# A change to a kernel

A Trainium2 kernel in raw Bass. Each change is traced through the code before it is run; then its result is given, and at the end why.

## The inputs

From the reference program:

~~~python
D_MODEL = 1024
BATCH = 1
SEQ = 512
DEPTH = 2
CHUNK = 64
NORM_EPS = 1e-6
FFN_HALF = 0.5
D_FF = 2816
A_HEAD_DIM = 64
A_WIDTH = D_MODEL // 2
A_HEADS = A_WIDTH // A_HEAD_DIM
W_LORA = 64
A_LORA = 64
G_LORA = 128
GN_EPS = 64e-5
A_PROJ = 3 * A_WIDTH + W_LORA + A_LORA + G_LORA
A_SPLITS = (A_WIDTH, 2 * A_WIDTH, 3 * A_WIDTH, 3 * A_WIDTH + W_LORA,
            3 * A_WIDTH + W_LORA + A_LORA)
B_WIDTH = D_MODEL // 2
B_BLOCKS = 8
B_BLOCK_DIM = B_WIDTH // B_BLOCKS
CONV_WIDTH = 4
LRU_C = 8.0
IN_PROJ = A_PROJ + 2 * B_WIDTH
C_HEAD_DIM = 64
C_HEADS = D_MODEL // C_HEAD_DIM
C_WIDTH = C_HEADS * C_HEAD_DIM
Q_BLOCK = 128
HEAD_DIM = 64
A_GROUPS = 4
A_WIDTH_2 = A_GROUPS * HEAD_DIM
A_CHUNK = 128
B_HEADS = 4
B_WIDTH_2 = B_HEADS * HEAD_DIM
RET_CHUNK = 128
ROPE_BASE = 10000.0
C_HEADS_2 = 8
C_KV_HEADS = 2
C_WIDTH_2 = C_HEADS_2 * HEAD_DIM
C_KV_WIDTH = C_KV_HEADS * HEAD_DIM
CMP_BLOCK = 32
CMP_STRIDE = 16
SEL_BLOCK = 64
N_SEL = 8
WINDOW = 512
CONV_WIDTH_2 = 3
def setup_inputs(seed=0):
    out = dict(first_inputs(seed))
    for name, value in second_inputs(seed + 1).items():
        if name != "x":
            out[name + "_2"] = value
    return out
def setup_inputs(seed=0):
    import zlib
    import numpy as np
    out = dict(_drawn_inputs(seed))
    spreads = {}
    factors = {'l0_k_k': 3.532, 'l0_gate_a_b': 8.0, 'l0_gate_x_b': 8.0}
    for name, (base, spread) in spreads.items():
        noise = np.random.default_rng([zlib.crc32(name.encode()), seed]).standard_normal(out[name].shape)
        drawn = base * np.exp(spread * noise) if base else spread * noise
        out[name] = __import__('jax').numpy.asarray(drawn.astype(out[name].dtype))
    for name, factor in factors.items():
        out[name] = (out[name] * factor).astype(out[name].dtype)
    return out
~~~

## The kernel

This version passes the check below. Parts that the changes do not touch are left out, as marked.

~~~python
import numpy as np
import concourse.bass as bass
from concourse import mybir
from contextlib import ExitStack
F32 = mybir.dt.float32
F32R = mybir.dt.float32r
ALU = mybir.AluOpType
ACT = mybir.ActivationFunctionType
AX = mybir.AxisListType.X
T = 512
D = 1024
DFF = 2816
NF = 22
CH = 8
NRAW = 4
NSPL = 4
# ... lines 17 to 31 left out
    at, out = 0, {}
# ... lines 33 to 36 left out
PC, NPC = param_columns()
# ... lines 38 to 46 left out
def constants():
# ... lines 48 to 73 left out
    inv = np.power(np.float32(10000.0), -np.arange(half, dtype=np.float32) / np.float32(half)).astype(np.float32)
# ... lines 75 to 86 left out
    at, where, arr = 0, {}, []
# ... lines 88 to 96 left out
CHUNKS = [66, 30, 66, 66, 32, 66, 32, 66, 32, 66]
BASE = [sum(CHUNKS[:s]) for s in range(10)]
# ... lines 99 to 111 left out
    def wait_ge(self, *events):
        for event in events:
            if not self.table:
                continue
            name, count = self.table[event]
            if self.passed.get(name, 0) < count:
                self.passed[name] = count
                self.engine.wait_ge(self.handles[name], count)
class Ring:
    def __init__(self, buffers):
        self.buffers, self.ended, self.held = buffers, [()] * len(buffers), set()
        self.all, self.at, self.where, self.former = tuple(range(len(buffers))), {}, {}, {}
    def plan(self, name, *ended, hold=False, group=None):
        group = group or self.all
        at = self.at.get(group, 0)
        while group[at % len(group)] in self.held:
            at += 1
        i = group[at % len(group)]
        self.at[group] = at + 1
        self.where[name], self.former[name], self.ended[i] = i, self.ended[i], ended
        if hold:
            self.held.add(i)
# ... lines 134 to 145 left out
          4: [(0, 4), (1, 4), (2, 0), (3, 0)], 5: [(2, 1), (3, 1)], 6: [(2, 2), (3, 2)], 7: [(2, 3), (3, 3)],
          8: [(2, 4), (3, 4)]}
STEPS_INV, STEPS_CHUNK, STEPS_NORM = 14, 7, 5
# ... lines 149 to 156 stand in the diff
    for i in range(STEPS_NORM):
        yield "norm", 3, i
def out_order(kt, early):
    if not early:
        for m in range(8):
            for k in range(kt):
                yield m, k, k == 0, k == kt - 1
        return
    rest = [k for k in range(kt) if k not in early]
    for ks in (early, rest):
        for m in range(4):
            for k in ks:
                yield m, k, k == early[0], k == rest[-1]
    for m in range(4, 8):
        for k in range(kt):
            yield m, k, k == 0, k == kt - 1
# ... lines 173 to 194 left out
def build(nc, a, order, known):
    ctx = ExitStack()
    with ctx:
# ... lines 198 to 205 left out
        def place(name, cols, dt=F32, at=None):
            if at is None:
                at = cur[0]
                cur[0] += -(-cols * 4 // 32) * 32
            return nc.alloc_sbuf_tensor_at(name, [128, cols], dt, offset=at), at
# ... lines 211 to 217 stand in the diff
        AH, a_at = place("AH", NF * T, F32R)
        AL, _ = place("AL", NF * T, F32R)
        WK, _ = place("WK", 2 * NF * T, at=a_at)
        SCR, _ = place("SCR", 5 * T)
        ACC, _ = place("ACC", T)
        RS, _ = place("RS", T)
        ADA, _ = place("ADA", 1024)
        PCT, _ = place("PCT", NPC)
        CST, _ = place("CST", 3 * 128)
        MOD, _ = place("MOD", 96)
        SML, _ = place("SML", 48)
        LNM, _ = place("LNM", 48)
        Ya, _ = place("Ya", 8 * T, at=a_at)
        YLa, _ = place("YLa", 4 * T, at=h_at)
        YLb, _ = place("YLb", 4 * T, at=h_at + 8 * T * 4)
# ... lines 233 to 257 left out
        def wk(u, n=1):
            return WK[:, u * T:(u + n) * T]
# ... lines 260 to 273 left out
        small = WK[:, 38 * T + 480:38 * T + 800]
        rwkv = {"RM": ACC[:], "LW": [wk(26 + j) for j in range(4)], "R0": wk(26), "SA": wk(27), "KT": wk(28),
                "BT": wk(29), "MID": small[:, 0:16], "DD": small[:, 16:32], "DM": small[:, 32:48],
                "DE": small[:, 48:64], "S": small[:, 64:320], "LV": WK[:, 38 * T:38 * T + 480], "Y": [wk(12), RS[:]],
                "MX": {}, "KQ": [wk(36), SCR[:, 2 * T:3 * T]]}
# ... lines 279 to 287 stand in the diff
        def u8(x, rows=slice(0, 128), first=0, n=32):
            return x[rows].rearrange("p (u x) -> p u x", u=8)[:, :, first:first + n]
        lru_places = [{"M2": wk(26), "A": wk(27), "U": wk(12)}, {"M2": wk(28), "A": wk(29), "U": RS[:]}]
        Y0 = WK[:, 14 * T:22 * T]
        stick = {"SP": [[WK[:, 26 * T + 1280 * (2 * i + h):26 * T + 1280 * (2 * i + h + 1)] for h in range(2)]
# ... lines 293 to 295 left out
        Y1 = WK[:, 16 * T:24 * T]
        STAGES = [((2, 0), (3, 256)), ((1, 0),), ((0, 0),)]
        WIDTH, AT_SP = [384, 384, 512], [0, 384, 768]
        def hyb_places(s):
            sm = WK[:, 23 * T:23 * T + NSM2]
            H = {n: sm[:, o:o + n_] for n, (o, n_) in SM2.items()}
            C1 = WK[:, 34 * T:41 * T]
            w1 = 23 * T + SM2["w1k"][0]
            W0 = WK[:, 20 * T + 1120:23 * T]
            H.update(C1=C1, PERM=C1[:, 0:128], CAUS=C1[:, 128:256], COS=C1[:, 256:768], SIN=C1[:, 768:1280],
                     DEC=[C1[:, 1280 + 512 * i:1792 + 512 * i] for i in range(4)], CMPM=C1[:, 3328:3456],
                     CMPN=C1[:, 3456:3584], VAB=[wk(16 + c) for c in range(4)],
                     VSW=[WK[:, 20 * T + 280 * c:20 * T + 280 * c + 280] for c in range(4)],
                     VA=WK[:, 16 * T:20 * T].rearrange("p (c g d) -> p c g d", c=4, g=8)[:, :, 0:4, :],
# ... lines 310 to 318 left out
        def ahead_of(s, i):
            return BASE[s] + max(8, i + AHEAD)
# ... lines 321 to 335 left out
        ps = Ring([b for b in banks])
        scr = Ring([SCR[:, i * T:(i + 1) * T] for i in range(5)])
# ... lines 338 to 384 left out
        def plan_mix0():
# ... lines 386 to 415 left out
            def inverse(p, i):
                lv, pair = i // 2, (2 * p, 2 * p + 1)
                if i == 0:
                    for c in pair:
                        for hf in range(2):
                            ps.plan(("lt", c, hf), ("ltm", c, hf))
                    for hf in range(2):
                        ps.plan(("ld", p, hf), ("ldc", p, hf))
                elif i % 2 == 0:
                    for c in pair:
                        ps.plan(("nm", c, lv), ("nmc", c, lv))
                elif i > 1:
                    for c in pair:
                        ps.plan(("dd", c, lv), ("w", c, lv))
            def chunk(c, i):
                if i < 3:
                    for hf in range(2):
                        nm = ("MT", "RB", "RK")[i]
                        ps.plan((nm, c, hf), (nm + "m", c, hf))
# ... lines 435 to 445 left out
            def norm(c, i):
                if i == 0:
                    ps.plan(("fmean", c), ("fy", c))
                elif i == 1:
                    scr.plan(("fq", c), ("fn", c), group=(4,))
                    ps.plan(("fvar", c), ("fln", c))
# ... lines 452 to 469 stand in the diff
            plan_postnorm(s, BASE[s] + 22, 8)
        def plan_mix1():
# ... lines 472 to 474 left out
            for i in range(6, 16):
                ps.plan(("proj", s, i), ("qk", i))
                plan_chunk(BASE[s] + i)
# ... lines 478 to 480 left out
            def scores(n):
                for h in range(2):
                    ps.plan(("z", n, h), ("att", n, h), group=zs)
            scores(0)
            for half, group in ((0, (2, 3, 4, 5)), (1, (6, 7, 2, 3))):
                for c in range(4):
                    ps.plan(("vp", s, half, c), ("v", half, c), group=group)
# ... lines 488 to 598 left out
        def tensor_program(e):
# ... lines 600 to 678 left out
            def sum_of_squares(s):
                w.wait_ge(("xacc", s, 7), ("boot_pool",), ("cst",), *ps.before("xsum", s))
                e.matmul(ps["xsum", s][:], MEANM, ACC[:], start=True, stop=True).then_inc(pe_done.did(("xsum", s)))
# ... lines 682 to 690 left out
            def project_out(s, wname, kt, pairs, ready, begin=0, end=None):
                tail = []
                for m, k, first, last in list(out_order(kt, EARLY_OUT.get(s)))[begin:end]:
# ... lines 694 to 707 left out
                    if last and m == 4 and s >= HYB0:
                        w.wait_ge(("yacc", s, 3), *ps.before("yhalf", s))
                        e.matmul(ps["yhalf", s][:], MEANM, ACC[:], start=True, stop=True).then_inc(
# ... lines 711 to 759 left out
            def mix0(s):
# ... lines 761 to 798 left out
                def products(name, c, lt, rt):
                    cs = slice(128 * c, 128 * c + 128)
                    w.wait_ge(("prep_dd",), *ps.before(name, c, 0), *ps.before(name, c, 1))
# ... lines 802 to 807 left out
                LD, NM, TT, W_, T64 = inv["LD"], inv["NM"], inv["TT"], inv["W"], inv["T64"]
                def inverse(p, i):
                    lv, pair = i // 2, (2 * p, 2 * p + 1)
                    if i == 0:
                        for c in pair:
                            products("lt", c, AA, KK)
                        w.wait_ge(*ps.before("ld", p, 0), *ps.before("ld", p, 1))
                        for o, (lt, rt) in ((0, (AA, KK)), (256, (KK, AA))):
                            for c in pair:
                                for j in range(4):
                                    for r in range(4):
                                        cs, q = slice(128 * c + 32 * r, 128 * c + 32 * r + 32), o + 128 * (c % 2) + 32 * j
                                        for hf in range(2):
                                            p0 = 64 * hf
                                            mm = e.matmul(ps["ld", p, hf][32 * r:32 * r + 32, q:q + 32],
                                                          wk(lt[j])[p0:p0 + 64, cs], wk(rt[j])[p0:p0 + 64, cs],
                                                          start=True, stop=True, skip_group_check=True)
                        mm.then_inc(pe_done.did(("ld", p)))
                    elif i == 1:
# ... lines 827 to 839 stand in the diff
                                             T6[0:32, 64 * u:64 * u + 32], start=True, stop=True, skip_group_check=True)
                                    mm = e.matmul(b[96:128, us], TTc[64:96, 128 * u + 96:128 * u + 128], Wc[64:96, us],
                                                  start=True, stop=True, skip_group_check=True)
                                else:
                                    w.wait_ge(("t64",))
                                    mm = e.matmul(b[64:128, 64 * u:64 * u + 64], TTc[0:64, 128 * u + 64:128 * u + 128],
                                                  T6[0:64, 64 * u:64 * u + 64], start=True, stop=True,
                                                  skip_group_check=True)
# ... lines 848 to 854 stand in the diff
                                if lv < 5:
                                    for r in range(0, 128, 32):
                                        rs = slice(r, r + 32)
                                        e.matmul(b[rs, us], Wc[rs, ut], n[rs, us], start=True, stop=True,
                                                 skip_group_check=True)
                                    for r in range(0, 128, 32):
                                        rs = slice(r, r + 32)
                                        mm = e.matmul(b[rs, ut], n[rs, us], Wc[rs, ut], start=True, stop=True,
                                                      skip_group_check=True)
                                elif lv == 5:
                                    e.matmul(b[32:64, us], TTc[32:64, 128 * u + 32:128 * u + 64], n[32:64, us],
                                             start=True, stop=True, skip_group_check=True)
                                    for r in (0, 64):
                                        q = 128 * u + r + 32
                                        mm = e.matmul(b[r:r + 32, us], n[r + 32:r + 64, us],
                                                      TTc[r + 32:r + 64, q:q + 32], start=True, stop=True,
                                                      skip_group_check=True)
                                else:
                                    mm = e.matmul(b[0:64, 64 * u:64 * u + 64], T6[64:128, 64 * u:64 * u + 64],
                                                  TTc[64:128, 128 * u + 64:128 * u + 128], start=True, stop=True,
                                                  skip_group_check=True)
                            mm.then_inc(pe_done.did(("dd", c, lv)))
                def chunk(c, i):
# ... lines 878 to 946 left out
                def norm(c, i):
# ... lines 948 to 955 left out
                    elif i == 2:
                        w.wait_ge(("glo",), *ps.before("fg", c))
                        for j in range(4):
                            mm = e.matmul(ps["fg", c][:, 128 * j:128 * j + 128], sm[:, 512 + 128 * j:640 + 128 * j],
# ... lines 960 to 966 stand in the diff
                        for c in range(4):
                            w.wait_ge(("bon", 3), *ps.before("vtp", c))
                            for j in range(4):
                                mm = e.transpose(ps["vtp", c][:, 128 * j:128 * j + 128],
# ... lines 971 to 979 stand in the diff
                project_out(s, "l0_w_out", 8, mixed, lambda k: ("ylo", 3) if k < 4 else ("ml", k))
            def mix1(s):
# ... lines 982 to 984 left out
                for i in range(6, 16):
                    project(s, i, "l1_w_qkv", cols[i])
                    if i == 6:
                        w.wait_ge(*ps.before("rcolp"))
                        for c in range(4):
                            mm = e.matmul(ps["rcolp",][:, c:c + 1], ACC[:, 128 * c:128 * c + 128], MEANM[:, 0:1],
# ... lines 991 to 1227 left out
        def scalar_program(e):
            w = Waits(e, handles, known)
            halved = [0]
            def halve_to(c):
                while halved[0] <= min(c, a["chunks"] - 1):
                    n = halved[0]
                    w.wait_ge(("raw", item_of(n)), *([("used", n - NSPL)] if n >= NSPL else []))
                    q, r = n % NSPL * 1024, item_of(n) % NRAW * 1024
                    e.activation(SPH[:, q:q + 1024], RAW[:, r:r + 1024], ACT.Copy).then_inc(hi_ready.did(("hi", n)))
                    halved[0] += 1
# ... lines 1238 to 1248 left out
            def squares_of_out(s):
                for m in range(8):
# ... lines 1251 to 1253 left out
                    if m == 0:
                        w.wait_ge(("out", s, 0), ("xsum", s), *([("rcolp",)] if s == MIX1 else []))
                        e.activation(ACC[:], ps["out", s, 0][:], ACT.Square).then_inc(act_done.did(("ysq", s, 0)))
# ... lines 1257 to 1272 left out
            def next_tile(s, k, free):
# ... lines 1274 to 1289 left out
                if s in GAINS:
                    if k or s == 0:
                        w.wait_ge(("x", s, k), free)
                        e.activation(hi, xt(k), ACT.Copy, scale=pc(GAINS[s], k)).then_inc(act_done.did(("hh", s, k)))
                    if k == 0:
                        w.wait_ge(*([("ysum", s - 1)] if s else []))
                        e.activation(ACC[:], xt(0), ACT.Square).then_inc(act_done.did(("xsq", s, 0)))
# ... lines 1297 to 1299 left out
                elif k:
                    w.wait_ge(("hx", s, k), free)
                    e.activation(hi, scr["hx", s, k], ACT.Copy).then_inc(act_done.did(("hh", s, k)))
# ... lines 1303 to 1314 left out
            def ffn(s):
# ... lines 1316 to 1318 left out
                for m in range(NF):
# ... lines 1320 to 1323 left out
                    e.activation(ah(m), scr["g", s, m], ACT.Copy).then_inc(act_done.did(("ah", s, m)))
# ... lines 1325 to 1327 left out
            def mix0(s):
# ... lines 1329 to 1338 left out
                def prep(j, q):
                    if q == 0:
# ... lines 1341 to 1349 left out
                        e.activation(wk(KK[j]), wk(K[j]), ACT.Copy, scale=pc("l0_k_k", j)).then_inc(
# ... lines 1351 to 1363 left out
                    elif q == 2:
# ... lines 1365 to 1367 left out
                        w.wait_ge(("cwm", j), *scr.before("ex", j))
                        e.activation(scr["ex", j], scr["cw", j], ACT.Exp).then_inc(act_done.did(("ex", j)))
                        w.wait_ge(("lw2", j), ("de", j))
                        e.activation(scr["cw", j], scr["cw", j], ACT.Exp, scale=-1.0).then_inc(
                            act_done.did(("enx", j)))
                for i in range(22):
                    halve_to(ahead_of(s, i))
                    m = MIX0_TILES[i]
                    if i < 14:
                        w.wait_ge(("pe0", i), ("om",), *ah_free(s))
                        e.activation(wk(m), scr["pc0", i], ACT.Copy, scale=om[:, m:m + 1]).then_inc(
                            act_done.did(("pa0", i)))
# ... lines 1380 to 1390 left out
                def lru(j, part):
                    L = lru_places[j % 2]
                    if part == 0:
# ... lines 1394 to 1398 left out
                        w.wait_ge(("pe0", 14 + j), ("pe0", 21), ("prep_dd",), *([("ml", 2 + j)] if j >= 2 else []))
# ... lines 1400 to 1419 left out
                    else:
                        w.wait_ge(("yb", j), ("proj", s, 21))
                        e.activation(hp(4 + j)[0], wk(GB[j]), ACT.Copy).then_inc(act_done.did(("mh", 4 + j)))
                def inverse(p, i):
# ... lines 1424 to 1449 stand in the diff
                        for name, dst, done in (("ktp", rwkv["KT"], "kt"), ("btp", rwkv["BT"], "bt")):
                            w.wait_ge((name, c), ("prep_dd",), *([("yp", c - 1)] if c else [("ml", 7)]))
                            e.activation(dst, ps[name, c][:], ACT.Copy).then_inc(act_done.did((done, c)))
                    elif i == 4:
                        for hf in range(2):
                            w.wait_ge(("r0p", c, hf))
                            e.activation(rwkv["R0"][:, 256 * hf:256 * hf + 256], ps["r0p", c, hf][:, 0:256],
                                         ACT.Copy).then_inc(act_done.did(("r0", c, hf)))
                    elif i == 5:
                        w.wait_ge(("sap", c))
                        e.activation(rwkv["SA"], ps["sap", c][:], ACT.Copy).then_inc(act_done.did(("sa_", c)))
                    elif i == 6:
                        w.wait_ge(("yp", c), *([("ylo", c - 2)] if c >= 2 else [("ml", 7)]))
                        e.activation(rwkv["Y"][c % 2], ps["yp", c][:], ACT.Copy).then_inc(act_done.did(("yc", c)))
                Kc = AH[:, 4 * T:8 * T].rearrange("p (j t) -> p j t", j=4)
                def norm(c, i):
# ... lines 1466 to 1471 left out
                        rsqrt_of(ps["fvar", c][:], scr["fq", c], EPSG, 1.0 / 64, ("fln", c), ("frs", c), c == 0)
                    elif i == 4:
                        w.wait_ge(("fo", c))
# ... lines 1475 to 1481 stand in the diff
                        for c in range(4):
# ... lines 1483 to 1491 stand in the diff
                squares_of_out(s)
                rsqrt_of_y(s, ("pe0", 21), ("ml", 7))
                next_tiles(s + 1)
            def mix1(s):
                rsqrt_of_x(s, *rs_free(s))
                rcol = SCRX[:, 0:4]
                for i in range(6, 16):
                    halve_to(ahead_of(s, i - 4))
                    if i == 6:
# ... lines 1501 to 1503 left out
                        e.activation(stick["IR"], IDENT, ACT.Copy)
                        e.activation(stick["CA"], stick["CONST"][:, 256:384], ACT.Copy).then_inc(
                            act_done.did(("masks1",)))
                halve_to(ahead_of(s, 15))
# ... lines 1508 to 1523 left out
                def out_hi(m):
                    w.wait_ge(("val", 3 * m + 2))
                    e.activation(ah(m), ps["ob", m][:], ACT.Copy).then_inc(act_done.did(("ah1", m)))
# ... lines 1527 to 1546 left out
            def scaled_out(s, l, o, *free):
# ... lines 1548 to 1552 left out
                for m in range(8):
# ... lines 1554 to 1557 left out
                    if m == 7:
                        for half, cs in enumerate(HALVES):
                            b = ps["out", s, 7] if half else ps["out70", s]
                            w.wait_ge(("out", s, 7) if half else ("out70", s))
                            e.activation(Y[:, 7 * T:8 * T][:, cs], b[:, cs], ACT.Copy, scale=modc(l, o, 7)).then_inc(
# ... lines 1563 to 1569 left out
                    e.activation(Y[:, m * T:(m + 1) * T], ps["out", s, m][:], ACT.Copy, scale=modc(l, o, m)).then_inc(
# ... lines 1571 to 1597 left out
            def conv(s):
                l = (s - CONV0) // 2
                cwn, cbn = f"conv_w_2{l}", f"conv_b_2{l}"
                for m in range(NF):
                    halve_to(ahead_of(s, 2 * m + 1))
                    for i, mt, nm in ((2 * m, m, "g"), (2 * m + 1, NF + m, "u")):
                        g = scr[nm, s, m]
                        w.wait_ge(("proj", s, i), *scr.before(nm, s, m))
# ... lines 1606 to 1611 left out
                    e.activation(ah(m), scr["g", s, m], ACT.Copy).then_inc(act_done.did(("ah", s, m)))
                scaled_out(s, l, 5, ("proj", s, 2 * NF - 1))
                layer_norm(s)
            def hyb(s):
# ... lines 1616 to 1624 left out
                def pieces(at):
                    for what, *x in HYB_PIECES.get(at, ()):
# ... lines 1627 to 1637 left out
                        elif what == "rety":
                            j = x[0]
                            w.wait_ge(("rv", s, j, 3))
                            e.activation(wk(QB[j]), ps["ret", s, j][:], ACT.Copy).then_inc(act_done.did(("rety", s, j)))
# ... lines 1642 to 1670 left out
                for i in range(6, 15):
                    halve_to(BASE[s] + i + 4 + AHEAD)
                    tile(i)
                    if i == 13:
                        w.wait_ge(("cmp", s, "v"), ("tables1", s))
                        e.activation(H["CA"], H["CAUS"], ACT.Copy).then_inc(act_done.did(("ca", s)))
                        e.activation(H["IR"], IDENT, ACT.Copy).then_inc(act_done.did(("caus", s)))
# ... lines 1678 to 1691 left out
                def by_keys(m, i):
# ... lines 1693 to 1695 left out
                    if i == 4:
                        e.activation(by_group[:, :, 1024:1280], ps["pt", s, m, i][:].rearrange("p (g x) -> p g x", g=2),
                                     ACT.Copy).then_inc(act_done.did(("ptk", s, m, i)))
                    else:
                        at = (0, 1280, 512)[i]
                        e.activation(H["PT"][:, at:at + 512], ps["pt", s, m, i][:], ACT.Copy).then_inc(
# ... lines 1702 to 1710 left out
                for m in range(8):
# ... lines 1712 to 1721 left out
                    if 1 <= m <= 4:
                        k = m - 1
                        w.wait_ge(("vp", s, 1, 3), ("sgo", s, k) if k < 2 else ("gnl0", s, k - 2))
                        e.activation(hp(k)[0], wk((U + QB)[k]), ACT.Copy).then_inc(act_done.did(("out_hi", s, k)))
                    if m % 2:
                        r = m // 2
                        w.wait_ge(("cval", s, r))
                        e.activation(hp(4 + r)[0], ps["so", s, r][:], ACT.Copy).then_inc(act_done.did(("nsh", s, r)))
# ... lines 1730 to 1741 left out
        def vector_program(e):
# ... lines 1743 to 1764 left out
            def halve_to(c):
                while halved[0] <= min(c, a["chunks"] - 1):
                    n = halved[0]
                    if n % 2 == 0 and 0 < n <= 2 * N_ADA:
                        ada(n // 2 - 1)
                    if n == 2 * N_ADA + 2:
                        mods(N_ADA // 8 - 1)
                    w.wait_ge(("hi", n))
                    q, r = n % NSPL * 1024, item_of(n) % NRAW * 1024
                    e.tensor_tensor(SPL[:, q:q + 1024], RAW[:, r:r + 1024], SPH[:, q:q + 1024].bitcast(F32),
                                    ALU.subtract).then_inc(lo_ready.did(("lo", n)))
                    halved[0] += 1
            def add_square(s, k):
                if s <= a["last"] and s in GAINS and k:
                    w.wait_ge(("xsq", s, k), *([("xacc", s, k - 1)] if k > 1 else []))
                    e.tensor_tensor(ACC[:], ACC[:], scr["xq", s, k], ALU.add).then_inc(dve_done.did(("xacc", s, k)))
# ... lines 1781 to 1804 left out
            def copies_of_out(s, *free):
                Y = out_of(s)
                for m in range(8):
                    halve_to(ahead_of_out(s, m))
                    w.wait_ge(("ysq", s, m) if m < 7 else ("ysq70", s), *free)
                    if 0 < m < 7:
                        w.wait_ge(*([("yacc", s, m - 1)] if m > 1 else []))
                        e.tensor_tensor(ACC[:], ACC[:], scr["yq", s, m], ALU.add).then_inc(
# ... lines 1813 to 1856 left out
                    e.tensor_tensor(g, ps["proj", s, 2 * m][:], RS[:], ALU.mult).then_inc(
                        dve_done.did(("gate", s, m)))
                    w.wait_ge(("proj", s, 2 * m + 1), *scr.before("u", s, m))
                    e.tensor_tensor(u, ps["proj", s, 2 * m + 1][:], RS[:], ALU.mult).then_inc(
                        dve_done.did(("up", s, m)))
# ... lines 1862 to 1867 left out
            def mix0(s):
# ... lines 1869 to 1875 left out
                MID, DD, DM, DE = rwkv["MID"], rwkv["DD"], rwkv["DM"], rwkv["DE"]
# ... lines 1877 to 1896 left out
                def prep(j, q):
# ... lines 1898 to 1926 left out
                    else:
# ... lines 1928 to 1933 left out
                        w.wait_ge(("enx", j))
                        e.tensor_tensor(wk(K[j]), wk(K[j]), cw, ALU.mult).then_inc(dve_done.did(("kcw", j)))
# ... lines 1936 to 1942 stand in the diff
                        e.tensor_tensor(scr["pc0", i], ps["proj", s, i][:], RS[:], ALU.mult).then_inc(
                            dve_done.did(("pe0", i)))
                    else:
                        e.tensor_tensor(wk((XB + GB)[i - 14]), ps["proj", s, i][:], RS[:], ALU.mult).then_inc(
                            dve_done.did(("pe0", i)))
# ... lines 1948 to 1964 left out
                e.tensor_tensor(DD[:, 0:15], DE[:, 0:15], DM[:, 1:16], ALU.mult).then_inc(dve_done.did(("prep_dd",)))
# ... lines 1966 to 2006 left out
                def inverse(p, i):
                    lv, pair = i // 2, (2 * p, 2 * p + 1)
                    if i == 0:
                        for c in pair:
                            for hf in range(2):
                                w.wait_ge(("lt", c), ("lv",), ("proj", s, 21))
# ... lines 2013 to 2022 stand in the diff
                                                    b[:, o:o + 256].rearrange("p (c i x) -> p c i x", c=2, i=4), mb,
# ... lines 2024 to 2048 stand in the diff
                                e.tensor_tensor(out, u8(Wc[:, 0:256], rs), u8(b[:, 0:256], rs), ALU.add)
                            for r in range(0, 128, 32):
                                rs = slice(r, r + 32)
                                x = e.tensor_tensor(u8(TTc, rs, r), u8(Wc[:, 256:512], rs), u8(b[:, 256:512], rs),
                                                    ALU.add)
                            x.then_inc(dve_done.did(("w", c, 4)))
                    elif i == 13:
                        for c in pair:
                            w.wait_ge(("dd", c, 6))
                            e.tensor_copy(u8(inv["TT"][c], slice(0, 64), 64, 64), u8(ps["dd", c, 6], slice(0, 64), 0, 64)
                                          ).then_inc(dve_done.did(("w", c, 6)))
                def chunk(c, i):
# ... lines 2061 to 2066 left out
                    elif i == 6 and c < 3:
                        w.wait_ge(("yp", c), ("state", c))
                        e.tensor_tensor(S, S, ps["sp", c][:, 0:256], ALU.add).then_inc(dve_done.did(("sadd", c)))
                        dd = DD.rearrange("p (j c) -> p j c", c=4)[:, :, c:c + 1].broadcast_to([128, 4, 64])
                        w.wait_ge(("sadd", c), ("prep_dd",))
                        e.tensor_tensor(Sv, Sv, dd, ALU.mult).then_inc(dve_done.did(("state", c + 1)))
                Rc = AH[:, 0:4 * T].rearrange("p (j t) -> p j t", j=4)
                Kc = AH[:, 4 * T:8 * T].rearrange("p (j t) -> p j t", j=4)
                Bc = WK[:, 22 * T:26 * T].rearrange("p (j t) -> p j t", j=4)
                def norm(c, i):
                    y, cs = rwkv["Y"][c % 2], slice(128 * c, 128 * c + 128)
# ... lines 2078 to 2093 left out
                    elif i == 4:
                        w.wait_ge(("yhi", c), ("fo", c))
                        e.tensor_tensor(Rc[:, :, cs], v4(y), Kc[:, :, cs].bitcast(F32), ALU.subtract).then_inc(
# ... lines 2097 to 2110 stand in the diff
                postnorm(s, "l0_mix_post_g")
            def mix1(s):
                for i in range(16):
                    halve_to(ahead_of(s, i))
                    w.wait_ge(("proj", s, i), ("rs", s), *ah_free(s))
                    e.scalar_tensor_tensor(wk(i), ps["proj", s, i][:], 0.125 if i < 8 else 1.0, RS[:], ALU.mult,
                                           ALU.mult).then_inc(dve_done.did(("qk", i)))
# ... lines 2118 to 2150 left out
            def residual_out(s):
# ... lines 2152 to 2157 left out
                def add_centred(k):
                    w.wait_ge(("yc", s, k), ("yacc", s, k - 1) if k > 4 else ("yacc0", s))
                    e.tensor_tensor(ACC[:], ACC[:], Y[:, k * T:(k + 1) * T], ALU.add).then_inc(
# ... lines 2161 to 2164 left out
                for m in range(8):
# ... lines 2166 to 2180 left out
                    if m == 0:
                        w.wait_ge(("ysum", s - 1), *([("xsum", s - 1)] if s - 1 in GAINS else []))
                        e.tensor_copy(ACC[:], y).then_inc(dve_done.did(("yacc", s, 0)))
                    elif m < 4:
                        w.wait_ge(("yacc", s, m - 1))
                        e.tensor_tensor(ACC[:], ACC[:], y, ALU.add).then_inc(dve_done.did(("yacc", s, m)))
                    if m == 4:
                        for k in range(4):
                            centre(k)
                        e.scalar_tensor_tensor(ACC[:], ps["yhalf", s][:], -8.0, ACC[:], ALU.mult, ALU.add).then_inc(
# ... lines 2191 to 2276 left out
                    e.tensor_copy(wk(HYB_TILES[i]), ps["proj", s, i][:]).then_inc(
                        dve_done.did(("pj", s, HYB_TILES[i])))
# ... lines 2279 to 2509 left out
            for k in range(8):
# ... lines 2511 to 2513 left out
                halve_to(boot_halves[k])
# ... lines 2515 to 2522 left out
        def gpsimd_program(e):
# ... lines 2524 to 2527 left out
            def mix0(s):
                RM, S = rwkv["RM"], rwkv["S"]
                w.wait_ge(("xsum", s))
                e.memset(RM, 1.0).then_inc(pool_done.did(("rm1",)))
                w.wait_ge(("rm1",))
# ... lines 2533 to 2540 stand in the diff
                H = hyb_places(s)
                w.wait_ge(*ah_free(s))
# ... lines 2543 to 2550 left out
        def sync_program(e):
# ... lines 2552 to 2578 left out
            for s in range(a["last"] + 1):
# ... lines 2580 to 2586 left out
                elif s == MIX1:
                    ahead(s)
                    w.wait_ge(*ah_free(s), ("lv",))
                    e.dma_start(wk(24)[:, 0:384], consts(["suffix", "ones", "later"])).then_inc(
                        landing(table_landed, ("sufl",)), 16)
                elif s in (HYB0, HYB1):
# ... lines 2593 to 2595 left out
                    e.dma_start(WK[:, 23 * T:23 * T + NSM2], a["sm2"][(s - HYB0) // 2]).then_inc(
# ... lines 2597 to 2715 left out
~~~

## The check

Each version is built for the chip and then run in the instruction-level simulator with its race detector on. The run must end, and the outputs must be finite and agree with the reference within bounds. A version can fail by a data race, a semaphore race, a deadlock, NaN or inf, wrong values, a read of memory that it has not written, or a refusal by the build. The simulator fills memory that was never written with NaN and refuses most reads of bytes that still belong to an earlier tile. The race detector takes semaphore waits and drains, with what follows from them, as order. Queue order serves between TensorE's matmuls and transposes, except in the row-tile case below; on another engine it does not order a compute instruction's write after an earlier compute instruction's read, whatever the distance. It also counts as data races, when nothing orders them, two engines on one PSUM bank and 32-partition quadrant, reads included; two matmuls from different row tiles of one tiling mode into one bank and quadrant; and two Pool instructions in which different Q7 cores both read or both write the same 16 partitions, the cores being counted from each operand's start partition. A wait on an engine's compute instruction covers its earlier compute instructions. Most reads of SBUF or PSUM bytes last written under another tensor's name are refused, padding included.

## Change 1, to the kernel above

~~~diff
--- before.py
+++ after.py
@@ -149,8 +149,6 @@
 def recurrence_steps():
     for c in range(4):
         for i in range(STEPS_CHUNK):
-            if c < 2:
-                yield "inverse", 1, STEPS_CHUNK * c + i
             yield "chunk", c, i
             if c and 0 < i <= STEPS_NORM:
                 yield "norm", c - 1, i - 1
@@ -211,7 +209,8 @@
         X, _ = place("X", 8 * T)
         RAW, _ = place("RAW", NRAW * CH * 128)
         SPH, _ = place("SPH", NSPL * CH * 128, F32R)
-        SPL, _ = place("SPL", NSPL * CH * 128, F32R)
+        SPL, spl_at = place("SPL", NSPL * CH * 128, F32R)
+        INV2, _ = place("INV2", 6 * T, at=spl_at)
         HH, h_at = place("HH", 8 * T, F32R)
         HL, _ = place("HL", 8 * T, F32R)
         Yh, _ = place("Yh", 8 * T, at=h_at)
@@ -279,9 +278,12 @@
         for hf in range(2):
             for i, name in enumerate(("MT", "RB", "RK")):
                 rwkv["MX"][name, hf] = wk(30 + 3 * hf + i)
-        inv = {"W": [SCR[:, c * T:(c + 1) * T] for c in range(2)], "LD": ACC[:],
-               "NM": [WK[:, 38 * T + 800 + 256 * c:38 * T + 1056 + 256 * c] for c in range(2)],
-               "T64": [SCR[:, (2 + c) * T:(3 + c) * T] for c in range(2)],
+        inv = {"W": [SCR[:, c * T:(c + 1) * T] for c in range(2)] + [INV2[:, c * T:(c + 1) * T] for c in range(2)],
+               "WP": [SCR[:, 0:2 * T], INV2[:, 0:2 * T]], "LD": [ACC[:], INV2[:, 4 * T:5 * T]],
+               "NM": [WK[:, 38 * T + 800 + 256 * c:38 * T + 1056 + 256 * c] for c in range(2)] +
+                     [INV2[:, 5 * T + 256 * c:5 * T + 256 * c + 256] for c in range(2)],
+               "T64": [SCR[:, (2 + c) * T:(3 + c) * T] for c in range(2)] +
+                      [INV2[:, (2 + c) * T:(3 + c) * T] for c in range(2)],
                "TT": [(YLa if c < 2 else YLb)[:, c % 2 * 2 * T:(c % 2 + 1) * 2 * T] for c in range(4)]}
         def b8(m, n=8):
             return m.rearrange("p (o x) -> p o x", o=1).broadcast_to([128, n, 32])
@@ -452,18 +454,17 @@
                 elif i == 2:
                     ps.plan(("fg", c), ("fo", c))
             for i in range(4):
-                scr.plan(("inv", i), ("dd", 2 + i % 2, 5 + i // 2), group=(i,))
+                scr.plan(("inv", i), ("dd", i % 2, 5 + i // 2), group=(i,))
             for i in range(STEPS_INV):
-                inverse(0, i)
+                for p in range(2):
+                    inverse(p, i)
                 for j, part in LRU_AT.get(i, ()):
                     lru(j, part)
                 if i == 1:
                     for c in range(4):
                         ps.plan(("vtp", c), ("vt", c))
             for what, c, i in recurrence_steps():
-                if what == "inverse":
-                    inverse(c, i)
-                elif what == "chunk":
+                if what == "chunk":
                     chunk(c, i)
                 else:
                     norm(c, i)
@@ -827,13 +828,13 @@
                         return
                     elif i % 2 == 0:
                         for c in pair:
-                            b, TTc, Wc, T6 = ps["nm", c, lv], TT[c], W_[c % 2], T64[c % 2]
+                            b, TTc, Wc, T6 = ps["nm", c, lv], TT[c], W_[c], T64[c]
                             w.wait_ge(("w", c, lv - 1), ("ldc", p, 0), ("ldc", p, 1), *ps.before("nm", c, lv))
                             for u in range(8):
                                 o, us = 256 * (u // 4) + 128 * (c % 2) + 32 * (u % 4), slice(32 * u, 32 * u + 32)
                                 if lv < 5:
                                     for r in range(0, 128, 32):
-                                        mm = e.matmul(b[r:r + 32, us], LD[r:r + 32, o:o + 32], Wc[r:r + 32, us],
+                                        mm = e.matmul(b[r:r + 32, us], LD[p][r:r + 32, o:o + 32], Wc[r:r + 32, us],
                                                       start=True, stop=True, skip_group_check=True)
                                 elif lv == 5:
                                     e.matmul(b[32:64, us], TTc[0:32, 128 * u + 32:128 * u + 64],
@@ -848,7 +849,7 @@
                             mm.then_inc(pe_done.did(("nm", c, lv)))
                     else:
                         for c in pair:
-                            b, TTc, Wc, T6, n = ps["dd", c, lv], TT[c], W_[c % 2], T64[c % 2], NM[c % 2]
+                            b, TTc, Wc, T6, n = ps["dd", c, lv], TT[c], W_[c], T64[c], NM[c]
                             w.wait_ge(("nmc", c, lv), *ps.before("dd", c, lv))
                             for u in range(8):
                                 us, ut = slice(32 * u, 32 * u + 32), slice(256 + 32 * u, 288 + 32 * u)
@@ -960,7 +961,8 @@
                                           wk(GLO)[:, 128 * c:128 * c + 128], start=True, stop=True)
                         mm.then_inc(pe_done.did(("fg", c)))
                 for i in range(STEPS_INV):
-                    inverse(0, i)
+                    for p in range(2):
+                        inverse(p, i)
                     for j, part in LRU_AT.get(i, ()):
                         lru(j, part)
                     if i == 1:
@@ -971,9 +973,7 @@
                                                  wk(V[j])[:, 128 * c:128 * c + 128], IDENT)
                             mm.then_inc(pe_done.did(("vtp", c)))
                 for what, c, i in recurrence_steps():
-                    if what == "inverse":
-                        inverse(c, i)
-                    elif what == "chunk":
+                    if what == "chunk":
                         chunk(c, i)
                     else:
                         norm(c, i)
@@ -1424,26 +1424,26 @@
                     pair = (2 * p, 2 * p + 1)
                     if i == 1:
                         for hf in range(2):
-                            w.wait_ge(("w0", p, hf), ("prep_dd",), *([("nm", 1, 4)] if p else []))
-                            e.activation(inv["LD"][:, 256 * hf:256 * hf + 256], ps["ld", p, hf][:, 0:256],
+                            w.wait_ge(("w0", p, hf), ("prep_dd",))
+                            e.activation(inv["LD"][p][:, 256 * hf:256 * hf + 256], ps["ld", p, hf][:, 0:256],
                                          ACT.Copy).then_inc(act_done.did(("ldc", p, hf)))
                     elif i == 10:
                         for c in pair:
                             w.wait_ge(("nm", c, 5), ("dd", c, 4))
-                            e.activation(inv["NM"][c % 2], ps["nm", c, 5][:, 0:256], ACT.Copy).then_inc(
+                            e.activation(inv["NM"][c], ps["nm", c, 5][:, 0:256], ACT.Copy).then_inc(
                                 act_done.did(("nmc", c, 5)))
                     elif i == 11:
                         for c in pair:
                             b, TTc = ps["dd", c, 5], inv["TT"][c]
-                            w.wait_ge(("dd", c, 5), *([("nm", c - 2, 6)] if p else []))
-                            e.activation(u8(inv["T64"][c % 2], slice(32, 64)), u8(b[:, 0:256], slice(32, 64)), ACT.Copy)
+                            w.wait_ge(("dd", c, 5))
+                            e.activation(u8(inv["T64"][c], slice(32, 64)), u8(b[:, 0:256], slice(32, 64)), ACT.Copy)
                             e.activation(u8(TTc, slice(64, 96), 96), u8(b[:, 0:256], slice(64, 96)), ACT.Copy)
                             e.activation(u8(TTc, slice(0, 32), 32), u8(b[:, 0:256], slice(0, 32)), ACT.Copy).then_inc(
                                 act_done.did(("w", c, 5)))
                     elif i == 12:
                         for c in pair:
-                            w.wait_ge(("nm", c, 6), *([("dd", c - 2, 6)] if p else []))
-                            e.activation(inv["T64"][c % 2][64:128, :], ps["nm", c, 6][64:128, :], ACT.Copy).then_inc(
+                            w.wait_ge(("nm", c, 6))
+                            e.activation(inv["T64"][c][64:128, :], ps["nm", c, 6][64:128, :], ACT.Copy).then_inc(
                                 act_done.did(("nmc", c, 6)))
                 def chunk(c, i):
                     if i == 3:
@@ -1475,7 +1475,8 @@
                         e.activation(Kc[:, :, 128 * c:128 * c + 128], y.rearrange("p (j t) -> p j t", j=4),
                                      ACT.Copy).then_inc(act_done.did(("yhi", c)))
                 for i in range(STEPS_INV):
-                    inverse(0, i)
+                    for p in range(2):
+                        inverse(p, i)
                     for j, part in LRU_AT.get(i, ()):
                         lru(j, part)
                     if i == 1:
@@ -1483,9 +1484,7 @@
                             w.wait_ge(("vtp", 3))
                             e.activation(wk(V[c]), ps["vtp", c][:], ACT.Copy).then_inc(act_done.did(("vt", c)))
                 for what, c, i in recurrence_steps():
-                    if what == "inverse":
-                        inverse(c, i)
-                    elif what == "chunk":
+                    if what == "chunk":
                         chunk(c, i)
                     else:
                         norm(c, i)
@@ -1936,7 +1935,7 @@
                         e.scalar_tensor_tensor(wk(AA[j]), wk(AA[j]), 0.5, cw, ALU.mult, ALU.mult).then_inc(
                             dve_done.did(("aacw", j)))
                 for i in range(22):
-                    halve_to(ahead_of(s, i))
+                    halve_to(min(ahead_of(s, i), BASE[s] + 21))
                     w.wait_ge(("proj", s, i), ("rs", s), *ah_free(s))
                     if i < 14:
                         w.wait_ge(*scr.before("pc0", i))
@@ -2013,10 +2012,10 @@
                                 e.tensor_tensor(v4(inv["TT"][c][:, 512 * hf:512 * hf + 512]), v4(ps["lt", c, hf][:]),
                                                 bc4(strict), ALU.mult).then_inc(dve_done.did(("ltm", c, hf)))
                     elif i == 1:
-                        W2 = SCR[:, 0:2 * T].rearrange("p (c k f i x) -> p c k f i x", c=2, k=2, f=2, i=4)
+                        W2 = inv["WP"][p].rearrange("p (c k f i x) -> p c k f i x", c=2, k=2, f=2, i=4)
                         for hf in range(2):
                             b = ps["ld", p, hf]
-                            w.wait_ge(("ld", p), *([("dd", 0, 5), ("dd", 1, 5)] if p else []))
+                            w.wait_ge(("ld", p))
                             for o, k, mask in ((0, 1, first), (256, 0, LV[:, 288:320])):
                                 mb = mask.rearrange("p (c i x) -> p c i x", c=1, i=1).broadcast_to([128, 2, 4, 32])
                                 x = e.tensor_tensor(W2[:, :, k, hf],
@@ -2024,25 +2023,24 @@
                                                     ALU.mult)
                             x.then_inc(dve_done.did(("w0", p, hf)))
                         for c in pair:
-                            Wc = inv["W"][c % 2].rearrange("p (u x) -> p u x", u=16)
+                            Wc = inv["W"][c].rearrange("p (u x) -> p u x", u=16)
                             w.wait_ge(("w0", p, 1))
                             e.tensor_tensor(Wc, Wc, b8(diag, 16), ALU.add).then_inc(dve_done.did(("w", c, 0)))
                     elif i % 2 == 0 and lv < 5:
                         for c in pair:
-                            w.wait_ge(("nm", c, lv),
-                                      *([("dd", c, lv - 1)] if lv > 1 else [("dd", c - 2, 5)] if p else []))
-                            e.tensor_tensor(u8(inv["NM"][c % 2]), u8(ps["nm", c, lv][:, 0:256]),
+                            w.wait_ge(("nm", c, lv), *([("dd", c, lv - 1)] if lv > 1 else []))
+                            e.tensor_tensor(u8(inv["NM"][c]), u8(ps["nm", c, lv][:, 0:256]),
                                             b8(LV[:, 288 + 32 * lv:320 + 32 * lv]),
                                             ALU.mult).then_inc(dve_done.did(("nmc", c, lv)))
                     elif i % 2 and lv < 4:
                         for c in pair:
-                            Wc = inv["W"][c % 2]
+                            Wc = inv["W"][c]
                             w.wait_ge(("dd", c, lv), ("w", c, lv - 1))
                             e.tensor_tensor(Wc, Wc, ps["dd", c, lv][:], ALU.add).then_inc(dve_done.did(("w", c, lv)))
                     elif i == 9:
                         for c in pair:
-                            Wc, TTc, T6, b = inv["W"][c % 2], inv["TT"][c], inv["T64"][c % 2], ps["dd", c, 4]
-                            w.wait_ge(("dd", c, 4), ("w", c, 3), ("ltm", c, 1), *([("nm", c - 2, 6)] if p else [("t64",)]))
+                            Wc, TTc, T6, b = inv["W"][c], inv["TT"][c], inv["T64"][c], ps["dd", c, 4]
+                            w.wait_ge(("dd", c, 4), ("w", c, 3), ("ltm", c, 1), ("t64",))
                             for r, out in ((0, u8(T6, slice(0, 32))), (32, u8(T6, slice(32, 64), 32)),
                                            (64, u8(Wc[:, 0:256], slice(64, 96)))):
                                 rs = slice(r, r + 32)
@@ -2097,14 +2095,15 @@
                             dve_done.did(("ylo", c)))
                 bonus(3)
                 for i in range(STEPS_INV):
-                    inverse(0, i)
+                    for p in range(2):
+                        inverse(p, i)
                     for j, part in LRU_AT.get(i, ()):
                         lru(j, part)
                 for what, c, i in recurrence_steps():
-                    if what == "inverse":
-                        inverse(c, i)
-                    elif what == "chunk":
+                    if what == "chunk":
                         chunk(c, i)
+                        if c < 2 and i in (1, 4):
+                            halve_to(BASE[s] + 22 + 2 * c + i // 4)
                     else:
                         norm(c, i)
                 copies_of_out(s)
@@ -2533,8 +2532,8 @@
                 e.memset(RM.rearrange("p (c t) -> p c t", c=4)[:, :, 0:1], 0.0).then_inc(pool_done.did(("rm",)))
                 w.wait_ge(*ah_free(s))
                 e.memset(S, 0.0).then_inc(pool_done.did(("state", 0)))
-                w.wait_ge(("bon", 3))
-                for c in range(2):
+                w.wait_ge(("bon", 3), ("proj", s, 21))
+                for c in range(4):
                     m = e.memset(u8(inv["T64"][c], slice(0, 32), 32), 0.0)
                 m.then_inc(pool_done.did(("t64",)))
             def hyb(s):
~~~

### Trace

1. Hunks in order.
- `recurrence_steps` drops the interleaved inverse steps.
- `INV2` (6T = 3072 columns) is placed at `spl_at`, over SPL (4096 columns).
- `inv` gets W, LD, NM and T64 for four chunks; pair 1's are in `INV2`.
- Plan: `scr` "inv" slots end on `dd` of chunks 0 and 1, and both pairs' inverses run per step.
- PE: indices become `W_[c]`, `T64[c]`, `NM[c]`, `LD[p]`, with the new loops.
- ACT: the same indices, and the p-only waits are dropped. Its 22-trip `halve_to(ahead_of(s, i))` is untouched.
- DVE: the 22-trip halving is clamped to `BASE[s] + 21`, indices change, and p-only waits go. Four `halve_to` calls are added in the recurrence.
- Pool: `t64` clears four tiles and also waits on `("proj", s, 21)`.

2. Overlay. With mix0 at s = 1, BASE is 66. SPL slot is n % 4. `INV2` columns 0..1023 (W[2], W[3]) are slot 0, 1024..2047 (T64[2], T64[3]) slot 1, and 2048..3071 (LD[1], NM[2], NM[3]) slot 2. Chunks 84, 85, 86 and 87 sit in slots 0, 1, 2 and 3. Does anything write `INV2` before PE has read them? DVE's first write waits `("ld", 1)`, issued on PE after projection 21, and a wait on an engine's compute instruction covers its earlier compute instructions. Pool waits projection 21. ACT's LD copy waits `w0`. The overlay start is ordered.

3. Overlay end. Chunk 88 overwrites slot 0 after DVE's `inverse(1, 13)`, which waited `("dd", 3, 6)`. That PE instruction follows every read of W, T64, LD and NM. The ACT copies reach it through `nmc`, and Pool's clear through `t64`. Slots 1 and 2 follow the same chain.

4. Are all T64[2] bytes written under `INV2`? Rows 0..31: DVE writes columns 0..31 of each 64, Pool columns 32..63. Rows 32..63: ACT writes the first half at i = 11, DVE the second at i = 9. Rows 64..127: ACT at i = 12. LD[1] is filled by two halves of 256, and its largest read ends at 256 + 128 + 96 + 32 = 512. Written throughout.

5. PSUM at step 0: p = 0 plans four `lt` and two `ld`, then p = 1 the same, twelve in all. If the ring has eight banks, the last four reuse the `lt` banks of p = 0, which `ltm` frees in DVE's `inverse(0, 0)`. The lru plan is left out. No stall follows from the printed part.

6. The removed waits guarded sharing between pairs: LD, W, NM and T64. Each now has separate storage, so these removals close. `scr` slots 0 and 1 last serve W at level 5 and slots 2 and 3 T64 at level 6, which the new `dd` events match.

7. Halving spans two engines. ACT: `w.wait_ge(("raw", item_of(n)), ("used", n - NSPL))` and then `hi`. DVE: `w.wait_ge(("hi", n))`, subtract, and then `lo`. DVE also runs `ada(n // 2 - 1)` for even n up to `2 * N_ADA`. RAW has four slots, indexed by `item_of(n) % NRAW`, so an item mapping distinct from n exists. MOD has 96 columns and `mods(N_ADA // 8 - 1)` works per eight items. Twelve groups of eight columns at eight items each suggest N_ADA = 96, so ada still interleaves until n = 192. The definitions of `item_of`, `N_ADA` and `AHEAD` are left out; this is an inference from sizes.

8. DVE now stops at 87 through the projection loop. ACT still goes to `ahead_of(1, 21)` = 66 + 21 + AHEAD. The question is whether ACT can get there. With one ada item before each even chunk, item(n) = n + n // 2. Chunk 88 is item 132 and ada(43) item 131; 89 is 133, ada(44) is 134, 90 is 135, and 91 is 136. Item 135 uses RAW slot 3, as does 131. Item 131 is consumed only by `ada(43)`, which DVE runs on reaching n = 88, now after the whole inverse. Item 136 shares slot 0 with 132, released by `lo(88)`, deferred as well.

9. Take AHEAD = 4, the value at which the four added halvings (22 to 25) restore exactly what the old loop reached. At i = 20 ACT calls `halve_to(90)` and waits `raw` 135. Its DMA must wait for the slot's reader, ada(43). ACT is ahead of its remaining mix0 work, including `ldc` and `nmc`. DVE's preparation waits `("enx", j)` before `kcw`, and PE's inverse needs `prep_dd` and `ldc`. DVE never gets to chunk(0, 1), so ada(43) never runs. The cycle is ACT on raw, raw on DVE, DVE on ACT. AHEAD = 3 also reaches 90 at i = 21, with the same result.

10. Take AHEAD = 2 or less. ACT then stops at 89 or earlier. DVE at chunk(1, 4) calls `halve_to(91)` and waits `("hi", 91)`. ACT's printed recurrence has no halving; the next is in `squares_of_out`, after all chunks. ACT's chunk(2) and chunk(3) copies depend on `state`, which DVE makes after that wait. This branch stops as well, unless an unseen ACT line halves there.

11. Would AHEAD = 4 without ada items in RAW pass? Chunks 88 to 91 would then fill four RAW slots exactly and ACT would get through, since `used` 84 to 87 arrive with the projections. So that branch rests on the interleaving from step 7. The `ada` call inside the halving loop and `item_of` itself support it.

12. Weighing. The memory overlay and dropped waits hold on the printed lines. The fault is that DVE's release of RAW is delayed past work for which ACT is needed, while ACT's lookahead is unchanged. It does not depend on timing. The forecast is a deadlock in mix0, with the hidden item mapping as the remaining doubt.

Verdict before the run: it deadlocks (chance of passing: 22 in 100).

### Result

The version deadlocked.

~~~text
DeadlockException: Deadlock detected!
simulate(): machine quiescent with 40 timeline(s) still parked — deadlock:
  Core 0: DVE waits for ACT, ACT waits for SP, SP waits for DVE.
  Core 0: DVE is stuck at I-19761 (EventSemaphore, just before kernel.py:1964): s_scalar_done (Sem101) is 157 and must be >= 158. ACT I-24800 (Activation, kernel.py:1389) would add 1, but comes 4 instructions after I-247
~~~

## Trying a fix

Step 9 found it: DVE's stop before line 1964 is `prep_dd`, missing ACT's count 158 (has 157). ACT likely waits for `raw`, SP for the deferred release. The cut message hides ACT's instruction. Repair also covers step 10: ACT needs the DVE clamp and matching recurrence halvings.

~~~diff
--- before.py
+++ after.py
@@ -1372,5 +1372,5 @@
                             act_done.did(("enx", j)))
                 for i in range(22):
-                    halve_to(ahead_of(s, i))
+                    halve_to(min(ahead_of(s, i), BASE[s] + 21))
                     m = MIX0_TILES[i]
                     if i < 14:
@@ -1487,4 +1487,6 @@
                     if what == "chunk":
                         chunk(c, i)
+                        if c < 2 and i in (1, 4):
+                            halve_to(BASE[s] + 22 + 2 * c + i // 4)
                     else:
                         norm(c, i)
~~~

ACT stops at 87 with DVE, finishes preparation and inverse, then supplies `hi` 88 to 91 at the steps where DVE asks. Each RAW reuse then follows a DVE release already reachable. The overlay is untouched. Remaining risks are SP issuing a table such as `lv` behind a blocked RAW item, the bank count at step 0, and a race in left-out lines. Chance of passing: 72 in 100.

The patched version passed the check.

The pass confirms that the two ACT hunks together close the cycle; neither was run alone, and the patched version was not run on a chip. It cures the fault: ACT's halvings now match DVE's. It gives up ACT's halving past chunk 87 during the projections. The forecast's worry about `lv` behind a blocked RAW item rested on left-out lines and did not come true.

## Why change 1 failed

The deciding rule is that a slot's refill waits for its reader. SP's lines for it are left out, but the message's wait of SP for DVE agrees with it. Before the change both engines used `halve_to(ahead_of(s, i))` in the 22-trip loop, so DVE's releases kept up with ACT's lookahead. The Trainium skill's page on debugging hangs names an unsatisfiable set of semaphore waits as a cause of kernel hangs, so a chip would hang too (not run).

The trace in hindsight. The forecast was right, and steps 8 and 9 decided it. DVE's wait for `("enx", j)` in step 9 is printed, but it is not where the run stopped: DVE stopped just before the `prep_dd` instruction, for a left-out ACT instruction that is not the `enx` one. The cycle is the same. Recounted: 88 + 44 = 132, 90 + 45 = 135, and 131 and 135 both fall in slot 3; 66 + 20 + 4 = 90. Steps 7 to 9 rested on left-out `item_of`, `N_ADA` and `AHEAD`. Step 10 puts its own stop too late: DVE's call in chunk(1, 1) is already `halve_to(90)`, since 66 + 22 + 2 + 0 = 90, so with ACT at 89 or earlier DVE would stop there at the latest, before chunk(1, 4); that branch would still deadlock. The stop in the preparation favours step 9 over step 10's later stop and speaks against step 11's case without ada items, but the exact item and `AHEAD` stay unprinted. The patched version passing supports steps 2 to 6: the `INV2` overlay and the dropped pair waits drew no complaint.

To carry over. When one engine's consumption from a shared staging ring is moved later, compare every other engine's lookahead in that ring, counting all items that occupy slots, and check that no engine waits for a refill before doing work the delayed consumer needs.
